# A change to a kernel

A Trainium2 kernel in Tile. Each change is traced through the code before it is run; then its result is given, and at the end why.

## The inputs

From the reference program:

~~~python
D_MODEL = 1024
BATCH = 1
SEQ = 512
DEPTH = 2
DEC_BATCH = 8
DEC_SEQ = 1
PAST_LEN = 1024
PAGE_SIZE = 128
N_A_LAYERS = DEPTH // 2
N_B_LAYERS = DEPTH - N_A_LAYERS
D_PLE = 256
EPS = 1e-6
D_RNN = (5 * D_MODEL) // 4
N_RG_BLOCKS = 16
RG_BLOCK = D_RNN // N_RG_BLOCKS
RG_CONV_W = 4
RG_C = 8.0
D_FF = 3 * D_MODEL
FFN_CONV_W = 3
HEAD_DIM = 64
N_HEADS = D_MODEL // HEAD_DIM
N_KV_HEADS = 2
HPG = N_HEADS // N_KV_HEADS
L_CMP = 32
D_CMP = 16
CMP_HIDDEN = 2 * HEAD_DIM
L_SLC = 64
N_SEL = 16
WINDOW = 512
Q_BLOCK = 128
ROPE_THETA = 10000.0
NEG = -1e30
kernel_name = 'hawk_nsa_yoco_decoder_step'
~~~

The reference program's inputs, by name, type and shape:

~~~text
x_prompt: float32 [1, 512, 1024]
x_sample: float32 [8, 1, 1024]
p_prompt: float32 [2, 1, 512, 256]
p_sample: float32 [2, 8, 1, 256]
cache_cmp_kv: float32 [80, 128, 2, 2, 64]
cache_slc_kv: float32 [80, 128, 2, 2, 64]
cache_win_kv: float32 [8, 512, 2, 2, 64]
state_rg_conv: float32 [1, 8, 3, 1280]
state_rg_h: float32 [1, 8, 1280]
state_ffn_conv: float32 [2, 8, 2, 6144]
page_table: int32 [8, 8]
g_mix: float32 [2, 1024]
g_ffn: float32 [2, 1024]
g_ple: float32 [2, 1024]
g_final: float32 [1024]
rg_w_in: float32 [1, 1024, 2560]
rg_conv_w: float32 [1, 4, 1280]
rg_conv_b: float32 [1, 1280]
rg_w_a: float32 [1, 16, 80, 80]
rg_b_a: float32 [1, 16, 80]
rg_w_x: float32 [1, 16, 80, 80]
rg_b_x: float32 [1, 16, 80]
rg_lambda: float32 [1, 1280]
rg_w_out: float32 [1, 1280, 1024]
g_kv: float32 [1024]
w_kv: float32 [1024, 768]
cmp_pos: float32 [32, 2, 64]
cmp_w1: float32 [2, 2048, 128]
cmp_b1: float32 [2, 128]
cmp_w2: float32 [2, 128, 64]
attn_w_qg: float32 [1, 1024, 1072]
attn_w_o: float32 [1, 1024, 1024]
ffn_w_up: float32 [2, 1024, 6144]
ffn_conv_w: float32 [2, 3, 6144]
ffn_conv_b: float32 [2, 6144]
ffn_w_down: float32 [2, 3072, 1024]
ple_w_in: float32 [2, 256, 1024]
ple_w_gate: float32 [2, 1024, 1024]
~~~

## The kernel

This version passes the check below. Parts that the changes do not touch are left out, as marked.

~~~python
from contextlib import ExitStack
import numpy as np
import concourse.bass as bass
import concourse.tile as tile
from concourse import mybir
from concourse._compat import with_exitstack
F32 = mybir.dt.float32
F32R = mybir.dt.float32r
BF = mybir.dt.bfloat16
I32 = mybir.dt.int32
AF = mybir.ActivationFunctionType
OP = mybir.AluOpType
# ... lines 13 to 15 left out
NP = 512
NS = 8
NT = NP + NS
HN = NT // 2
TC = 524
# ... lines 21 to 24 left out
T_BUFS = 59
W_BUFS = 8
RAW_BUFS = 3
CID, CRM, CG, CMD, CMC = 0, 128, 256, 384, 512
# ... lines 29 to 54 left out
    ang = (inv[p % 32][:, None] * pos[None, :]).astype(f)
    c[:, CCOS:CCOS + NT] = np.cos(ang)
    c[:, CSIN:CSIN + NT] = np.sin(ang)
    return c
VECS = (("g_mix", 16), ("g_ffn", 16), ("g_ple", 16), ("g_final", 8), ("g_kv", 8), ("rg_conv_w", 40),
        ("rg_conv_b", 10), ("rg_lambda", 10), ("rg_b_a", 10), ("rg_b_x", 10), ("cmp_b1", 2),
        ("ffn_conv_w", 288), ("ffn_conv_b", 96))
def gate_tiles(m):
    lo, hi = m * 128, m * 128 + 128
    b0, b1 = lo // 80, (hi - 1) // 80
    return sorted({k for b in range(b0, b1 + 1) for k in range(b * 80 // 128, (b * 80 + 79) // 128 + 1)})
GOFF = [sum(2 * len(gate_tiles(q)) * 128 for q in range(m)) for m in range(11)]
def pack(inputs):
    a = {n: np.ascontiguousarray(inputs[n]) for n in _INS}
    a["consts"] = constants()
    vec = np.concatenate([a[n].reshape(r, 128) for n, r in VECS])
    a["vecs"] = np.ascontiguousarray(vec.T)
    gates = np.zeros((128, GOFF[10]), np.float32)
    for m in range(10):
        ks = gate_tiles(m)
        lo, hi = m * 128, m * 128 + 128
        for gi, n in enumerate(("rg_w_a", "rg_w_x")):
            for ki, k in enumerate(ks):
                o = GOFF[m] + (gi * len(ks) + ki) * 128
                for b in range(lo // 80, (hi - 1) // 80 + 1):
                    c0, c1 = max(lo, b * 80), min(hi, b * 80 + 80)
                    p0, p1 = max(k * 128, b * 80), min(k * 128 + 128, b * 80 + 80)
                    if p0 < p1:
                        gates[p0 - k * 128:p1 - k * 128, o + c0 - lo:o + c1 - lo] = \
                            a[n][0, b, p0 - b * 80:p1 - b * 80, c0 - b * 80:c1 - b * 80]
    a["gates"] = gates
    hist = a["state_rg_conv"][0].reshape(8, 3, 10, 128).transpose(3, 1, 2, 0).reshape(128, 240)
    h0 = a["state_rg_h"][0].reshape(8, 10, 128).transpose(2, 1, 0).reshape(128, 80)
    a["rg_state"] = np.concatenate([hist, h0], 1)
    a["ffn_state"] = np.ascontiguousarray(
        a["state_ffn_conv"].reshape(2, 8, 2, 48, 128).transpose(0, 4, 2, 3, 1).reshape(2, 128, 768))
    for n in _PACKED:
        del a[n]
    return a
@with_exitstack
def kernel_body(ctx: ExitStack, tc: tile.TileContext, I, O):
    nc = tc.nc
    act, dve, pool, pe, sp = nc.scalar, nc.vector, nc.gpsimd, nc.tensor, nc.sync
    P = ctx.enter_context(tc.tile_pool(name="sb", bufs=1))
    scope = ctx.enter_context(ExitStack())
    PP = scope.enter_context(tc.tile_pool(name="ps", bufs=1, space=PSUM))
    pbuf = dict(mm=3, tr=2)
    def T(dt=F32):
        return P.tile([128, TC], dt, name="t", tag="t", bufs=T_BUFS)
    def W(dt=F32R):
        return P.tile([128, 1024], dt, name="w", tag="w", bufs=W_BUFS)
    def RAW():
        return P.tile([128, 2048], F32, name="raw", tag="raw", bufs=RAW_BUFS)
    def MM():
        return PP.tile([128, 2, 512], F32, name="mm", tag="mm", bufs=pbuf["mm"])
    def TR():
        return PP.tile([128, 512], F32, name="tr", tag="tr", bufs=pbuf["tr"])
    def SC():
        return PP.tile([128, 512], F32, name="sc", tag="sc", bufs=pbuf["sc"])
    def f32(ap):
        return ap.bitcast(F32)
# ... lines 116 to 119 left out
    def split(src, hi, lo, hi_eng=None, lo_eng=None):
        if hi_eng is None or hi_eng is act:
            act.activation(hi, src, AF.Copy)
        else:
            hi_eng.tensor_copy(hi, src)
        (lo_eng or dve).tensor_sub(lo, src, f32(hi))
    def splits(*items):
        for src, hi, lo in items:
            act.activation(hi, src, AF.Copy)
        for src, hi, lo in items:
            dve.tensor_sub(lo, src, f32(hi))
    def mm3(out, wh, wl, xh, xl, start, stop):
        pe.matmul(out, wh, xh, start=start, stop=False)
        pe.matmul(out, wh, xl, start=False, stop=False)
        pe.matmul(out, wl, xh, start=False, stop=stop)
    cst = P.tile([128, CCOS], F32, name="cst")
    x = P.tile([128, 8, NT], F32, name="x")
    vec = P.tile([128, 530], F32, name="vec")
    onesf = P.tile([128, 2], F32, name="onesf")
    ident = cst[:, CID:CID + 128]
    raws_x = [W(F32) for _ in range(4)] + [RAW()]
# ... lines 141 to 149 left out
    def x_block(tb):
        rows = 128 if tb < 4 else NS
        for q in range(0, 8, 4):
            ps = TR()
            for a in range(4):
                pe.transpose(ps[:, a * rows:(a + 1) * rows],
                             raws_x[tb][:rows, (q + a) * 128:(q + a + 1) * 128], ident[:rows, :rows])
            eng = act.copy if q and tb != 3 else dve.tensor_copy
            eng(x[:, q:q + 4, tb * 128:tb * 128 + rows], k3(ps[:, :4 * rows], 4))
    voff = {n: sum(r for _, r in VECS[:q]) for q, (n, _) in enumerate(VECS)}
# ... lines 160 to 162 left out
    sml = P.tile([128, 64], F32, name="sml")
    rgs = P.tile([128, 2, 10], F32, name="rgs")
    def rg_scales():
        lam = vec[:, voff["rg_lambda"]:voff["rg_lambda"] + 10]
        z, a, b, c = (sml[:, 10 * q:10 * q + 10] for q in range(4))
        dve.tensor_scalar(a, lam, -1.0, None, op0=OP.mult)
# ... lines 169 to 174 left out
        dve.tensor_scalar(c, b, 1.0 / 17, 1.0 / 15, op0=OP.mult, op1=OP.add)
# ... lines 176 to 180 left out
        dve.scalar_tensor_tensor(a, c, 2.0, a, op0=OP.mult, op1=OP.add)
        dve.tensor_scalar(rgs[:, 0, :], a, 4.0, None, op0=OP.mult)
        dve.tensor_scalar(rgs[:, 1, :], a, -8.0, None, op0=OP.mult)
    class Stream:
# ... lines 185 to 194 left out
        def ahead(self, limit=None):
# ... lines 196 to 198 left out
            while self.nsplit < top and len(self.live) < W_BUFS // 2:
# ... lines 200 to 202 left out
                src, k, m = v(raw)
                hi, lo = W(), W()
# ... lines 205 to 284 left out
    def half(ps, hf):
        return ps[hf] if isinstance(ps, tuple) else ps[:, hf, :]
    def emit_k(ps, h, l, ki, xh, xl, first, last, m=128):
        seq = ((h, xh), (h, xl), (l, xh))
        for q, (w, xx) in enumerate(seq):
            for hf in range(2):
                pe.matmul(half(ps, hf)[:m, 0:HN], w[:, ki, :m], xx[:, hf * HN:(hf + 1) * HN],
                          start=first and q == 0, stop=last and q == 2)
# ... lines 293 to 296 left out
    def dense(N, K, rhs, post, kouter=1, parts=1, m=128, n0=0, mid=None, at=None, alloc=None):
        n = n0
        while n < N:
            g = min(kouter if n == n0 else 1, N - n)
            us = [[ws.take() for _ in range(parts)] for _ in range(g)]
            pss = [(alloc or MM)() for _ in range(g)]
            kk = K // parts
            for step, (k, a) in enumerate(order(K, g)):
                h, l = us[a][k // kk][1]
                emit_k(pss[a], h, l, k % kk, rhs[k][0], rhs[k][1], k == 0, k == K - 1, m)
                key = k if g < 3 else step
                if at is not None and (g > 2 or a == g - 1) and key in at:
                    at[key]()
            if mid is not None:
                mid()
            for a in range(g):
                for u, _ in us[a]:
                    ws.done(u)
                post(n + a, pss[a])
            ws.ahead()
            at = None
            n += g
    class Norm:
        def __init__(self):
            self.acc, self.n = None, 0
        def add(self, xj):
            sq = T()
# ... lines 324 to 329 left out
        def rstd(self):
            acc = self.acc[:, :NT]
            ps = TR()
            for c in range(5):
                c0 = c * 128 if c < 4 else NT - 128
# ... lines 335 to 351 left out
        def bcast(self, y, c0=120):
# ... lines 353 to 375 left out
    def mul_halves(dst, ps, r, m=128):
# ... lines 377 to 379 left out
        for hf in range(2):
# ... lines 381 to 423 left out
    with tc.manual_schedule():
        sp.dma_start(ident, I["consts"][:, 0:128])
# ... lines 426 to 458 left out
        dense(1, 8, xg, lambda n, ps: xps.append(ps))
        dense(2, 8, xg, lambda n, ps: xps.append(ps), n0=1)
        ws.stop = 3
        dense(3, 8, xg, lambda n, ps: xps.append(ps), n0=2, at={1: lambda: rst.append(nm.bcast(y, 0))})
# ... lines 463 to 471 left out
    for k in range(3):
        dst = pre if k == 0 else tm2
        pool.tensor_mul(dst, hst[:, k], cw[:, k, :].unsqueeze(2).to_broadcast([128, 10, 8]))
# ... lines 475 to 477 left out
    pti = P.tile([128, 8], I32, name="pti")
    ptf = P.tile([128, 8], F32, name="ptf")
    idx = P.tile([128, 8], I32, name="idx")
# ... lines 481 to 485 left out
    dve.tensor_scalar(idx, ptf, 16.0, cst[:, CPM:CPM + 1], op0=OP.mult, op1=OP.add)
# ... lines 487 to 494 left out
    xcs = [None] * 10
# ... lines 496 to 505 left out
    def conv_xr():
        m, xr, xc = xq.pop(0)
        for d in (1, 2, 3):
            dve.scalar_tensor_tensor(xc[:, :NP], xr[:, 3 - d:3 - d + NP], V("rg_conv_w", (3 - d) * 10 + m),
                                     xc[:, :NP], op0=OP.mult, op1=OP.add)
        pool.tensor_add(xc[:, NP:NT], xc[:, NP:NT], pre[:, m, :])
        h, l = T(F32R), T(F32R)
        split(xc[:, :NT], h[:, :NT], l[:, :NT])
        xcs[m] = (h, l)
    for m in range(3):
        post_xr(m, xps[m])
    xps = None
    ws.ahead()
    rg_scales()
    dense(10, 8, xg, post_xr, n0=3)
    rr, xi, zz, aa, yh = {}, {}, {}, {}, [None] * 10
    def gates(m):
        ks = gate_tiles(m)
        nk = len(ks)
        u, (h, l) = ws.take()
        pr, pi = MM(), MM()
        for gi, ps in enumerate((pr, pi)):
            for ki, k in enumerate(ks):
                emit_k(ps, h, l, gi * nk + ki, xcs[k][0], xcs[k][1], ki == 0, ki == nk - 1)
        ws.done(u)
        r, i = T(), T()
        act.activation(halves(r[:, :NT]), pr[:, :, 0:HN], AF.Sigmoid, bias=V("rg_b_a", m))
        act.activation(halves(i[:, :NT]), pi[:, :, 0:HN], AF.Sigmoid, bias=V("rg_b_x", m))
        xc = T()
        pool.tensor_add(xc[:, :NT], f32(xcs[m][0][:, :NT]), f32(xcs[m][1][:, :NT]))
        pool.tensor_mul(i[:, :NT], i[:, :NT], xc[:, :NT])
        rr[m], xi[m] = r, i
        ws.ahead()
    def decay(m):
        r = rr[m][:, :NT]
# ... lines 541 to 543 left out
    def ratio(m):
        t, a = rr[m][:, :NT], aa[m][:, :NT]
        dve.scalar_tensor_tensor(a, a, 1.0, t, op0=OP.add, op1=OP.mult)
        dve.tensor_scalar(a, a, -1.0, 1.0, op0=OP.mult, op1=OP.add)
    def root(m):
        act.activation(rr[m][:, :NT], rr[m][:, :NT], AF.Sqrt)
    def drive(m):
        t, a, u = rr[m][:, :NT], aa[m][:, :NT], xi[m][:, :NT]
        dve.scalar_tensor_tensor(t, a, 1.0, t, op0=OP.add, op1=OP.mult)
        pool.memset(t[:, 0:1], 1.0)
        (dve if m % 3 == 2 else pool).tensor_mul(u, t, u)
    def scan(m):
        h, a, u = rr[m], aa.pop(m)[:, :NT], xi.pop(m)[:, :NT]
        dve.tensor_tensor_scan(h[:, :NP], a[:, :NP], u[:, :NP], 0.0, op0=OP.mult, op1=OP.add)
# ... lines 558 to 562 left out
    def gated(m):
        z = zz[m][:, :NT]
        (dve if m > 6 else pool).tensor_mul(z, z, rr.pop(m)[:, :NT])
    def out_split(m):
        h, l = T(F32R), T(F32R)
        split(zz.pop(m)[:, :NT], h[:, :NT], l[:, :NT])
        yh[m] = (h, l)
    def y_unit(m, mid):
        def post(_, ps):
            z = zz[m] = T()
            evac_scaled(z[:, :NT], ps, rstd)
        dense(1, 8, xg, post, mid=mid)
    SLOTS = ["e0 e1 r0 e2 r1 e3 r2", "e4 r3 e5 r4 e6 r5", "e7 r6 e8 r7 e9 r8 r9",
             "s0 s1 d0 s2 d1 s3 d2 c0 s4 d3 c1 s5 d4 c2", "s6 d5 c3 s7 d6 c4 s8 s9 d7 c5 g0 g1 g2 g3",
             "d8 c6 d9 c7 g4 p0 c8 p1 c9", "o0 p2 o1 p3 g5 o2", "o3 p4 o4 p5 g6", "o5 p6 o6 g7", "p7 o7 g8",
             "p8 o8 g9 p9 o9"]
    STEP = dict(e=decay, r=ratio, s=root, d=drive, c=scan, g=gelu, p=gated, o=out_split)
    def slot(i):
        for w in SLOTS[i].split():
            STEP[w[0]](int(w[1:]))
    with tc.manual_schedule():
        for m in range(10):
            gates(m)
            if m:
                xcs[m - 1] = None
            else:
                conv_xr()
        for m in range(10):
            y_unit(m, lambda: slot(m))
        slot(10)
    xcs = None
    xg = None
    def state_rows(stash, nr, dst):
        w = nr * 10
        ps = TR()
        tc.keep_in_program_order(pe.transpose(ps[:w, 0:128], stash.rearrange("p r m -> p (r m)"), ident))
        t = T()
        act.copy(t[:w, 0:128], ps[:w, 0:128])
        for r in range(nr):
            sp.dma_start(dst(r), t[r * 10:(r + 1) * 10, 0:128])
    def rows10(ap):
        return ap.rearrange("(m p) -> m p", p=128)
    def ple_load(i):
        t = [T() for _ in range(3)]
# ... lines 607 to 611 left out
    def ple_in(t):
        ph, pl = [T(F32R) for _ in range(2)], [T(F32R) for _ in range(2)]
        for a in range(2):
            for col, blocks in ((0, [(t[q // 2][:, (q % 2) * 256 + a * 128:(q % 2) * 256 + (a + 1) * 128], 128)
                                     for q in range(4)]),
                                (NP, [(t[2][:NS, a * 128:(a + 1) * 128], NS)])):
                ps = TR()
                n = 0
                for src, rows in blocks:
                    pe.transpose(ps[:, n:n + rows], src, ident[:rows, :rows])
                    n += rows
                split(ps[:, :n], ph[a][:, col:col + n], pl[a][:, col:col + n])
        return list(zip(ph, pl))
    def pin_units(pt):
        res = []
        for g in range(2):
            u, (h, l) = ws.take()
            for n in range(4):
                ps = MM()
                for k in range(2):
                    emit_k(ps, h[:, :, n * 128:(n + 1) * 128], l[:, :, n * 128:(n + 1) * 128], k,
                           pt[k][0], pt[k][1], k == 0, k == 1)
                t = T()
                act.copy(halves(t[:, :NT]), ps[:, :, 0:HN])
# ... lines 636 to 640 left out
    def into_x(gname, goff, nm, out):
        def post(n, ps):
            xn = x[:, n, :]
            dve.tensor_add(halves(xn), halves(xn), ps[:, :, 0:HN])
            if nm is not None:
# ... lines 646 to 648 left out
    def ffn_state(i):
        a, b = T(), T()
        for k, t in enumerate((a, b)):
# ... lines 652 to 654 left out
            pool.tensor_mul(v, v, w.unsqueeze(2).to_broadcast([128, 48, 8]))
# ... lines 656 to 659 left out
    def ffn(i, xg, nmr, pv, nm, xgn):
        st = k3(T()[:, 0:480], 10)
        tiles, hh, pt = {}, {}, []
        def half(j, ps):
            up, t = T(), T()
            pool.memset(up[:, 0:2], 0.0)
            evac_scaled(up[:, 2:2 + NT], ps, nmr.r)
            pool.tensor_copy(st[:, :, j], up[:, NP:NP + 10])
            act.activation(t[:, :NT], up[:, 2:2 + NT], AF.Identity, scale=V("ffn_conv_w", 144 * i + 96 + j), bias=V("ffn_conv_b", 48 * i + j))
            for d in (1, 2):
                dve.scalar_tensor_tensor(t[:, :NP], up[:, 2 - d:2 - d + NP], V("ffn_conv_w", 144 * i + (2 - d) * 48 + j),
                                         t[:, :NP], op0=OP.mult, op1=OP.add)
            pool.tensor_add(t[:, NP:NT], t[:, NP:NT], pv[:, j, :])
            return t
        def post(q, ps, j):
            tiles[q] = half(j + 24 * q, ps)
            if q:
# ... lines 677 to 680 left out
                split(a, h[:, :NT], l[:, :NT])
# ... lines 682 to 703 left out
    def ffn_state_out(i, st):
        for q0, n in ((0, 4), (4, 1)):
# ... lines 706 to 711 left out
            for q in range(n):
                for e in range(2):
                    r = 2 * (q0 + q) + e
                    dst = O["ffn_conv_prompt"][i, 0, r] if r < 2 else O["ffn_conv_sample"][i, r - 2, 1]
                    sp.dma_start(dst.rearrange("(m p) -> m p", p=128),
                                 t[e * 48:(e + 1) * 48, q * 128:(q + 1) * 128])
    def ple_tail(n, after):
        dve.tensor_add(x[:, n, :], x[:, n, :], zs.pop(n)[:, :NT])
        after(n)
    def ple(i, xg, nmr, pin, after, n0=0, N=8):
# ... lines 722 to 730 left out
        dense(N, 8, xg, post, kouter=3, n0=n0, at=nmr.hooks(11, 19))
# ... lines 732 to 739 left out
    dense(4, 10, yh, p, parts=2, kouter=2)
# ... lines 741 to 743 left out
    dense(8, 10, yh, p, parts=2, n0=4)
# ... lines 745 to 754 left out
    w1h = [[T(F32R) for _ in range(4)] for _ in range(2)]
    w1l = [[T(F32R) for _ in range(4)] for _ in range(2)]
    def w1(j, k):
        a = slice((k % 4) * 128, (k % 4 + 1) * 128)
# ... lines 759 to 763 left out
    def w1_split(j, q0, q1):
        for q in range(q0, q1):
            split(w1r[j][:, q * 512:(q + 1) * 512], w1h[j][q][:, 0:512], w1l[j][q][:, 0:512])
    posr = T()
    sp.dma_start(posr[:32, 0:128], I["cmp_pos"].rearrange("l j d -> l (j d)"))
    ps = TR()
    pe.transpose(ps[:, 0:32], posr[:32, 0:128], ident[:32, :32])
    posf = P.tile([128, 2, 16], F32, name="posf")
    poshl = P.tile([128, 2, 16, 2], F32R, name="poshl")
# ... lines 773 to 778 left out
    bias = P.tile([128, 2, 3], F32, name="bias")
    rmat = cst[:, CRM:CRM + 128]
    kv, R = [None] * 6, {}
    KV = (2, 3, 4, 5, 0, 1)
    def cmp_bias():
        ps = TR()
        for j in range(2):
            for k in range(16):
                for q, w in enumerate(w1(j, k)):
# ... lines 788 to 790 left out
        act.copy(brow[0:2, 0:256], ps[0:2, 0:256])
        return brow
    def cmp_bias_t(brow):
        ps = TR()
        for j in range(2):
            pe.transpose(ps[:, 2 * j:2 * j + 2], brow[0:2, j * 128:(j + 1) * 128], ident[:2, :2])
# ... lines 797 to 801 left out
        t = kv[KV[n]] = T()
        evac_scaled(t[:, :NT], ps, R["r"])
    def TR2():
        return TR(), TR()
    def OB():
        return PP.tile([128, 512], F32, name="o", tag="o", bufs=pbuf["o"])
    qps = [0]
# ... lines 809 to 819 stand in the diff
        dve.tensor_add(rot[:, :NT], rot[:, :NT], tmp[:, :NT])
        return rot
    vst = [[T(F32R), T(F32R)] for _ in range(2)]
    def vstack(br, tb, src):
        dst = vst[br][tb // 2].rearrange("p n -> p n")[:, 0:512].rearrange("p (t g s d) -> p t g s d", t=2, g=2, s=2)
        split(k3(src, 2), dst[:, tb % 2, :, 0, :], dst[:, tb % 2, :, 1, :])
    def kv_rows(tb):
        ps, t = TR(), T()
        c0 = tb * 128
        for q in range(4):
            pe.transpose(ps[:, q * 128:(q + 1) * 128], kv[2 + q][:, c0:c0 + 128], ident)
        act.copy(t[:, 0:512], ps)
        for q, name in enumerate(("slc_kv_prompt", "win_kv_prompt")):
            sp.dma_start(O[name][0, c0:c0 + 128].rearrange("t j g d -> t (j g d)"), t[:, q * 256:(q + 1) * 256])
# ... lines 834 to 836 left out
    def kv_rows_sample():
        ps = TR()
        for q in range(4):
            pe.transpose(ps[:NS, q * 128:(q + 1) * 128], kv[2 + q][:, NP:NT], ident)
        act.copy(kvs[:NS, 0:512], ps[:NS, :])
        sp.dma_start(O["slc_kv_sample"].rearrange("b t j g d -> (b t) (j g d)"), kvs[:NS, 0:256])
        sp.dma_start(wso[:, 511, :], kvs[:NS, 256:512])
        for t in svf:
            dve.tensor_copy(k3(t[64:72, 0:512], 4), kvs[:NS, 128:256].unsqueeze(1).to_broadcast([NS, 4, 128]))
        split(kv[2][:, NP:NT], knh, knl)
    def cmp_rows(tb):
        ps, t = TR(), T()
        c0, rows = (tb * 128, 128) if tb < 4 else (NP, NS)
        for q in range(2):
            pe.transpose(ps[:rows, q * 128:(q + 1) * 128], kv[q][:, c0:c0 + rows], ident)
        dve.tensor_copy(t[:rows, 0:256], ps[:rows, 0:256])
        dst = (O["cmp_kv_prompt"][0, c0:c0 + 128].rearrange("t j g d -> t (j g d)") if tb < 4
               else O["cmp_kv_sample"].rearrange("b t j g d -> (b t) (j g d)"))
        sp.dma_start(dst, t[:rows, 0:256])
    knh, knl = P.tile([128, 8], F32R, name="knh"), P.tile([128, 8], F32R, name="knl")
    skh, skl = T(F32R), T(F32R)
    svf = [T() for _ in range(2)]
    for t in svf:
        pool.memset(t[:64, 0:512], 0.0)
    for t in (skh, skl):
        pool.memset(f32(t[:, 0:512]), 0.0)
    kch, kcl = P.tile([128, 2, 64], F32R, name="kch"), P.tile([128, 2, 64], F32R, name="kcl")
    vcp = [T(F32R) for _ in range(2)]
    groups = [(0, 1, 2), (3, 4, 5), (6, 7, NS)]
    NB = 6
    NH = 63 * NB
    raws, gts, fls, hids, hps = {}, {}, {}, {}, {}
    def s1_raw(gr, q):
        if gr < 3 and groups[gr][q] < NS:
            raws[gr, q] = gather(I["cache_cmp_kv"], groups[gr][q])
    def s1_rows(gr, j, q):
        raw = raws[gr, q]
        for g in range(2):
            t = T()
            (act.copy if g else dve.tensor_copy)(k3(t[:, 0:512], 8), raw[:, :, j, g * 64:(g + 1) * 64])
            gts.setdefault((gr, j), []).append(t)
        if j:
            raws.pop((gr, q))
            s1_raw(gr + 1, q)
    def prompt_t(j, i, hv_, lv_):
        for o in (hv_, lv_):
            dve.memset(f32(o[:, :, 32:64, 4:6]), 0.0)
        for g in range(2):
            src = kv[j][g * 64:(g + 1) * 64, 0:NP].rearrange("p (q t r) -> p t q r", t=2, r=8)
            for r in range(2):
                ho, lo = (o[r * 64:(r + 1) * 64, :, 0:32, 4 + g] for o in (hv_, lv_))
                split(src[:, :, :, 2 * i + r], ho, lo)
    def s1_t(gr, j, i):
        h, l = W(), W()
        hv_, lv_ = (q[:, 0:128 * NB].rearrange("p (t q b) -> p t q b", t=2, b=NB) for q in (h, l))
        for b0, n in ((0, 4), (4, 2)):
            if len(gts[gr, j]) == b0:
                prompt_t(j, i, hv_, lv_)
                break
            ps = TR()
            for b in range(n):
                pe.transpose(ps[:, b * 128:(b + 1) * 128], gts[gr, j][b0 + b][:, i * 128:(i + 1) * 128], ident)
            src = ps[:, 0:n * 128].rearrange("p (b q t) -> p t q b", b=n, t=2)
            split(src, hv_[:, :, :, b0:b0 + n], lv_[:, :, :, b0:b0 + n])
# ... lines 901 to 903 left out
    def s1_m(gr, j, i):
        if j == 0 and i == 0:
            hps[gr] = MM()
        ps = hps[gr][:, j, 0:NH]
        h, l = fls.pop((gr, j, i))
        for n, (t, off) in enumerate(((0, 0), (0, 1), (1, 0), (1, 1))):
            wh, wl = w1(j, off * 8 + t * 4 + i)
            c0 = t * 64 * NB + off * NB
            xh, xl = h[:, c0:c0 + NH], l[:, c0:c0 + NH]
            pe.matmul(ps, wh, xh, start=i == 0 and n == 0, stop=False)
            pe.matmul(ps, wh, xl, start=False, stop=False)
            pe.matmul(ps, wl, xh, start=False, stop=i == 3 and n == 3)
# ... lines 916 to 922 left out
    def s1_out(gr, alloc=None):
# ... lines 924 to 926 left out
        ns, b0 = len(seqs), seqs[0]
        ps = (alloc or MM)()
# ... lines 929 to 989 left out
    xgm = []
    with tc.manual_schedule():
# ... lines 992 to 995 left out
        dense(2, 8, xgk, post_kv, kouter=2,
              at={4: root_k, 5: lambda: w1_split(0, 0, 2), 6: seq(bcast_k, lambda: w1_split(0, 2, 4))})
        scope.close()
        PP = scope.enter_context(tc.tile_pool(name="ps", bufs=1, space=PSUM))
        pbuf = dict(mm=2, tr=4)
        s1_raw(0, 0)
        dense(3, 8, xgk, post_kv, n0=2, at={3: lambda: rope_kv(2), 4: lambda: w1_split(1, 0, 2)})
        dense(4, 8, xgk, post_kv, n0=3, at={3: lambda: rope_kv(4), 4: lambda: w1_split(1, 2, 4)})
# ... lines 1004 to 1006 left out
        dense(5, 8, xgk, post_kv, n0=4)
        for q in range(3):
            s1_rows(0, 0, q)
        dense(6, 8, xgk, post_kv, n0=5, at={4: lambda: s1_t(*steps[0]), 6: lambda: s1_t(*steps[1])})
# ... lines 1011 to 1018 left out
        for n in range(len(steps)):
# ... lines 1020 to 1022 left out
            for r in ROWS.get(n, ()):
# ... lines 1024 to 1034 left out
            if 15 <= n < 23:
                j = n - 15
                xgm.append(make_xg(x[:, j, :], V("g_mix", 8 + j)))
# ... lines 1038 to 1044 left out
        PP = scope.enter_context(tc.tile_pool(name="ps", bufs=1, space=PSUM))
        pbuf = dict(sc=3, tr=4, o=1)
        dense(1, 8, xgm, post_g, m=48, at={2: lambda: ws.ahead(ws.nsplit + 1), 4: lambda: s1_out(2, TR2)}, alloc=QP)
# ... lines 1048 to 1052 left out
        dve.tensor_scalar(rstd8[:, :NT], rstd[:, :NT], 0.125, None, op0=OP.mult)
    gq = P.tile([128, 4, 16, 3], F32, name="gq")
    gs = P.tile([NS, 48], F32, name="gs")
    g128 = P.tile([128, 3], F32, name="g128")
    gcv = P.tile([128, 4, 16], F32, name="gcv")
    def gate_t():
        ps = TR()
        for tb in range(4):
            pe.transpose(ps[:, tb * 48:(tb + 1) * 48], gz[:48, tb * 128:(tb + 1) * 128], ident[:48, :48])
        pe.transpose(ps[:NS, 192:240], gz[:48, NP:NT], ident[:48, :48])
        act.copy(gq.rearrange("p t h c -> p t (h c)"), k3(ps[:, 0:192], 4))
        act.copy(gs, ps[:NS, 192:240])
        for b in range(NS):
            sp.dma_start(g128[16 * b:16 * b + 16, :], gs[b:b + 1, :].rearrange("p (h c) -> p h c", c=3))
        dve.tensor_mul(gcv, gq[:, :, :, 0], cst[:, CVAL:CVAL + 4].unsqueeze(2).to_broadcast([128, 4, 16]))
    cb = T(BF)
    idb, mdb, mcb = (cb[:, q * 128:(q + 1) * 128] for q in range(3))
    dve.tensor_copy(idb, ident)
    dve.tensor_copy(mdb, cst[:, CMD:CMD + 128])
    dve.tensor_copy(mcb, cst[:, CMC:CMC + 128])
    def qstack(src, e):
        t = T(F32R)
        a, o = slice(e * 64, (e + 1) * 64), slice((1 - e) * 64, (2 - e) * 64)
        act.activation(t[a, :NP], src[a, :NP], AF.Copy)
        pool.tensor_sub(t[o, :NP], src[a, :NP], f32(t[a, :NP]))
        return t
    pcT = {}
    def cmp_quad(qd):
        g = qd // 2
        ps = TR()
        sv = ps.rearrange("p (i h c) -> p i h c", i=4, h=4)
        pe.matmul(sv, idb, k3(mcb, 4).unsqueeze(2).to_broadcast([128, 4, 4, 32]), start=True, stop=False)
        for i in range(4):
            for p in range(2):
                h, l = (q[:, i * 128:(i + 1) * 128] for q in qst[2 * qd + p])
# ... lines 1088 to 1092 left out
    def cmp_soft(qd, ps):
        pr = T()
        p16 = k3(pr[:, 0:512], 16)
        s16 = P.tile([128, 3, 16], F32, name="s16", tag="s16", bufs=2)
        dve.tensor_reduce(s16[:, 0, :], k3(ps, 16), AX.X, OP.max, negate=True)
        dve.tensor_tensor(p16, k3(ps, 16), s16[:, 0, :].unsqueeze(2).to_broadcast([128, 16, 32]), op=OP.add)
# ... lines 1099 to 1101 left out
        dve.tensor_mul(k3(s16[:, 2, :], 4), k3(s16[:, 2, :], 4), gcv[:, :, 4 * qd:4 * qd + 4])
        pool.tensor_mul(p16, p16, s16[:, 2, :].unsqueeze(2).to_broadcast([128, 16, 32]))
        return pr
    def cmp_t(qd, pr):
        pt = TR()
        for i in range(4):
            pe.transpose(pt[:, i * 128:(i + 1) * 128], pr[:, i * 128:(i + 1) * 128], ident)
# ... lines 1109 to 1117 stand in the diff
        if n == 0:
            gate_t()
        else:
            after_q(n - 1, TR2)
        if n == 6:
            for q in range(6):
                qpt.append(W() if q < 4 else T(F32R))
                pool.memset(f32(qpt[q][:, 0:1024 if q < 4 else 128]), 0.0)
# ... lines 1126 to 1135 stand in the diff
            cq[n // 2] = cmp_soft(n // 2, cmp_quad(n // 2))
            if n > 1:
                cmp_t(n // 2 - 1, cq.pop(n // 2 - 1))
    kst, k0 = {}, {}
    def kstack(g, br, part=None):
        s = kv[2 + 2 * br][g * 64:(g + 1) * 64, :NP]
        own, oth = (slice(q * 64, (q + 1) * 64) for q in (g, 1 - g))
        if not part:
# ... lines 1144 to 1149 left out
        if part != 0:
            act.activation(h[oth, :NP], s, AF.Copy)
            dve.tensor_sub(l[oth, :NP], s, f32(h[own, :NP]))
            for q in range(2):
                c = q * 256 + br * 128
                pool.tensor_copy(k0[g][:, c:c + 128], f32(kst[br, g][q][:, 0:128]))
    def bq(t, b):
        return t[:, b * 128:(b + 1) * 128]
    st8 = P.tile([128, 24], F32, name="st8")
    mk = P.tile([128, 4, 16], F32, name="mk")
# ... lines 1160 to 1183 stand in the diff
        kw = kws[b] = T()
        sp.dma_start(k3(kw[:, 0:512], 4), cwk[b].rearrange("(p r) c -> p r c", r=4)[:, :, 0:128])
        sp.dma_start(kw[0:1, 0:128], kvs[b:b + 1, 256:384])
    def sample_s(b, part):
        kh, kl, wh, wl = prev[0]
        for q in range(0 if part else 2):
            a = slice(q * 512, (q + 1) * 512)
            mm3(ps_sl[q], bq(qrh, b), bq(qrl, b), kh[:, a], kl[:, a], b == 0, b == NS - 1)
# ... lines 1192 to 1204 stand in the diff
        a = slice(which * 64, which * 64 + 64)
        split(sq[:, a], sqh[:, a], sql[:, a])
    def sample_c():
        for b in range(NS):
            kb = [q[:, b * 64:(b + 1) * 64] for q in (skh, skl)]
            mm3(ps_c[:, 0:64], bq(qch, b), bq(qcl, b), kb[0], kb[1], b == 0, b == NS - 1)
    def sample_cs():
        pool.memset(pc[:, 0:64], 0.0)
        dve.tensor_reduce(col(0), ps_c[:, 0:63], AX.X, OP.max, negate=True)
        act.activation(pc[:, 0:63], ps_c[:, 0:63], AF.Exp, bias=col(0), accum_out=col(1))
        dve.reciprocal(col(2), col(1))
        dve.tensor_scalar(pc[:, 0:63], pc[:, 0:63], col(2), None, op0=OP.mult)
    def sample_i():
        ps = TR()
        pe.matmul(ps[:, 0:64], cst[:, CG:CG + 128], pc[:, 0:64], start=True, stop=True)
# ... lines 1220 to 1224 left out
                          AX.X, OP.add)
        dve.tensor_reduce(col(3), mk[:, 0, 0:14], AX.X, OP.min)
        blkid = cst[:, CBLK:CBLK + 14]
        dve.scalar_tensor_tensor(mk[:, 1, 0:14], mk[:, 0, 0:14], col(3), blkid, op0=OP.is_equal, op1=OP.mult)
        dve.tensor_reduce(col(4), mk[:, 1, 0:14], AX.X, OP.max)
        dve.memset(mk[:, 2, :], 0.0)
        dve.tensor_scalar(mk[:, 2, 1:15], blkid, col(4), NEG, op0=OP.is_equal, op1=OP.mult)
# ... lines 1232 to 1244 stand in the diff
        return res
    PS = {}
    def sample_p(part):
        if part == 0:
            ps = TR()
# ... lines 1250 to 1260 stand in the diff
    def v_load(n):
        if n < NS:
            b = VORD[n]
            if b not in svs:
                svs[b] = gather(I["cache_slc_kv"], b)
            vw = vws[b] = T()
            sp.dma_start(k3(vw[:, 0:512], 4), cwk[b].rearrange("(p r) c -> p r c", r=4)[:, :, 128:256])
            sp.dma_start(vw[0:1, 0:128], kvs[b:b + 1, 384:512])
    def sample_v(n, part):
        b = VORD[n]
        a = slice(b * 16, (b + 1) * 16)
        sv, vw = svs[b], vws[b]
        items = [(PS["c"][:72, a], svf[b // 4][:72, (b % 4) * 128:(b % 4 + 1) * 128])]
        items += [(PS["w"][r][:, a], vw[:, r * 128:(r + 1) * 128]) for r in range(4)]
        items += [(PS["s"][r][:, a], sv[:, r, 1, :]) for r in range(8)]
        ps = TR()
        items = items[part * 13 // VN:(part + 1) * 13 // VN]
        for q, (p, v) in enumerate(items):
            pe.matmul(ps[:, 0:16], v, p, start=q == 0, stop=q == len(items) - 1)
        o = PS["o"][:, a]
        def out():
            if part:
                dve.tensor_add(o, o, ps[:, 0:16])
            else:
                act.copy(o, ps[:, 0:16])
        later.append(out)
        if part == VN - 1:
            del svs[b], vws[b]
            v_load(n + 3)
    osm = P.tile([128, 8, 8], F32, name="osm")
    osh, osl = P.tile([128, 8, 8], F32R, name="osh"), P.tile([128, 8, 8], F32R, name="osl")
    def sample_o():
        ov = k3(PS["o"][:, 0:128], 8)
        for g in range(2):
            for e in range(2):
                s = ov[g * 64:(g + 1) * 64, :, 8 * g:8 * g + 8].rearrange("p b (j e) -> p e j b", e=2)[:, e]
                act.copy(osm[e * 64:(e + 1) * 64, 4 * g:4 * g + 4, :], s)
        split(osm, osh, osl)
        PS.clear()
# ... lines 1300 to 1302 left out
    def scores(h, i):
# ... lines 1304 to 1306 left out
        if i < 2:
            ps = TR() if h < 2 else SC()
# ... lines 1309 to 1316 left out
            pe.matmul(sv[:, :, i * 128:n], idb, mdb.unsqueeze(1).to_broadcast([128, 2, 128]), start=False, stop=True)
            P_[h, i] = [sv[:, 0, :], sv[:, 1, :]], sv
        else:
            pss = [SC(), SC()]
            for br in range(2):
                for q in range(2):
                    pe.matmul(pss[br][:, 0:n], l, kst[br, g][q][:, 0:n], start=q == 0, stop=False)
                pe.matmul(pss[br][:, i * 128:n], idb, mdb, start=False, stop=True)
            P_[h, i] = [q[:, 0:n] for q in pss], None
    def maxima(h, i):
        sv, both = P_[h, i]
        s = P.tile([128, 4, 2], F32, name="sm", tag="sm", bufs=8)
        if both is not None:
# ... lines 1330 to 1364 left out
        ps = TP[br] = TR()
# ... lines 1366 to 1372 left out
        ps = TP.pop(br)
# ... lines 1374 to 1408 left out
        qr[p] = None
# ... lines 1410 to 1423 left out
    def wo_split(q):
        c, v, last = ws.units[ws.nsplit]
        src = v(ws.raws[c])[0][:, (q % 2) * 4:(q % 2) * 4 + 4, :]
        h, l = (k3(T(F32R)[:, 0:512], 4) for _ in range(2))
        split(src, h, l)
        wo.append((h, l))
        if q % 2:
            ws.nsplit += 1
            ws.used += 1
            if last:
                del ws.raws[c]
# ... lines 1435 to 1437 left out
    def wo_mm(a, js):
        while len(wps) <= a:
            wps.append([SC() if 2 * len(wps) + hf < 3 else TR() for hf in range(2)])
        for j in js:
            h, l = wo[2 * a + j // 4]
            for q, (w, xx) in enumerate(((h, 0), (h, 1), (l, 0))):
                for hf in range(2):
                    pe.matmul(wps[a][hf][:, 0:HN], w[:, j % 4, :], OT[j][xx][:, hf * HN:(hf + 1) * HN],
                              start=j == 0 and q == 0, stop=j == 7 and q == 2)
    def attend(k):
# ... lines 1448 to 1465 left out
        if later:
            later.pop(0)()
        for f in extra.get(k, ()):
# ... lines 1469 to 1471 left out
        if ok(a + 1):
# ... lines 1473 to 1476 left out
            if (hn, i) == (0, 3):
                qs_.pop(0)
            if (a + 1) % 4 == 3 and a > 3:
                qs_.pop(hn)
            if (a + 1) % 4 == 0 and 0 < a < 59:
                hq = (a + 1) // 4 + 1
                qs_[hq] = qstack(qr[hq // 2], hq % 2)
# ... lines 1484 to 1503 left out
        for n, js in WOK.get(k, ()):
# ... lines 1505 to 1511 left out
    dense(7, 8, xgm, post_q, alloc=QP)
    def post_q7(n, ps):
        t = qt[7] = T()
        evac_scaled(t[:, :NT], ps, rstd8)
        qst[7] = T(F32R), T(F32R)
        act.activation(qst[7][0][:, :NP], t[:, :NP], AF.Copy)
        dve.tensor_copy(sq[:, 56:64], t[:, NP:NT])
# ... lines 1519 to 1544 stand in the diff
                sample_k(b + 2)
            sample_s(b, 0)
            if b >= 6:
                attend(2 * b - 17)
            sample_s(b, 1)
# ... lines 1550 to 1557 stand in the diff
                qs_[b - 3] = qstack(qr[0], b - 3)
        qrh = qrl = prev = None
        ps_n = TR()
        mm3(ps_n[:, 0:8], qah[:, 0:128], qal[:, 0:128], knh, knl, True, True)
        qah = qal = None
        qpt.clear()
        maskb = cst[:, CMB:CMB + 8]
        sl, pw = [T(), T()], T()
        def slc_mask(q):
            dve.tensor_tensor(sl[q][:, 0:512].rearrange("p (r k e) -> p r k e", r=4, e=8),
                              ps_sl[q].rearrange("p (r k e) -> p r k e", k=16, e=8),
                              mk[:, 2, :].unsqueeze(1).unsqueeze(3).to_broadcast([128, 4, 16, 8]), op=OP.add)
        def win_exp():
            dve.tensor_reduce(col(11), ps_w, AX.X, OP.max, negate=True)
            act.activation(pw[:, 0:512], ps_w, AF.Exp, bias=col(11), accum_out=col(12))
        def slc_new():
            dve.tensor_mul(mk[:, 3, 0:8], ps_n[:, 0:8], maskb)
            dve.tensor_reduce(col(5), mk[:, 3, 0:8], AX.X, OP.add)
        def slc_max(q):
            dve.tensor_reduce(col(6 + 8 * q), sl[q][:, 0:512], AX.X, OP.max)
        def slc_top():
            dve.tensor_tensor(col(6), col(6), col(14), op=OP.max)
            dve.tensor_tensor(col(6), col(6), col(5), op=OP.max)
            dve.tensor_scalar(col(7), col(6), -1.0, None, op0=OP.mult)
        def slc_exp(q):
            act.activation(sl[q][:, 0:512], sl[q][:, 0:512], AF.Exp, bias=col(7), accum_out=col(8 + 7 * q))
            if q:
                act.activation(col(9), col(5), AF.Exp, bias=col(7))
# ... lines 1586 to 1599 stand in the diff
            f()
        extra.update({-1: [slc_new], 2: [lambda: slc_max(0)], 3: [lambda: slc_max(1), slc_top], 4: [lambda: slc_exp(0), win_scale], 5: [lambda: slc_exp(1)], 6: [slc_sum, slc_scale]})
        for u in range(-1, NU + 6):
            attend(u)
            if u == -1:
                for n in range(3):
                    v_load(n)
# ... lines 1607 to 1610 left out
        for a in range(3):
            for hf in range(2):
                xc = x[:, a, hf * HN:(hf + 1) * HN]
                dve.tensor_add(xc, xc, wps[a][hf][:, 0:HN])
# ... lines 1615 to 1621 left out
    PP = scope.enter_context(tc.tile_pool(name="ps", bufs=1, space=PSUM))
    pbuf = dict(mm=3, tr=2)
    pvf = ffn_state(1)
    dense(8, 8, OT, into_x("g_ffn", 8, nm, xgn), n0=3)
# ... lines 1626 to 1640 left out
    def final_t(n, halves_=(0, 1)):
# ... lines 1642 to 1647 left out
        q, a = n // 4, slice((n % 4) * 128, (n % 4 + 1) * 128)
        ps = TR()
        for h in halves_:
            for tb in (2 * h, 2 * h + 1):
                pe.transpose(ps[:, tb * 128:(tb + 1) * 128], t[:, tb * 128:(tb + 1) * 128], ident)
        if 1 in halves_:
            ps2 = ps if len(halves_) == 1 else TR()
            pe.transpose(ps2[:, 0:128], t[:, NT - 128:NT], ident)
        for h in halves_:
            for tb in range(2):
                (act.copy if n % 2 or len(halves_) == 1 else dve.tensor_copy)(yw[h, q][tb][:, a], ps[:, h * 256 + tb * 128:h * 256 + (tb + 1) * 128])
        if 1 in halves_:
            (dve.tensor_copy if n % 2 else act.copy)(ys[q][:, a], ps2[:, 0:128])
    pin1 = pins.pop()
    ple(1, xgp, nmr, pin1, after1, 0, 6)
    zq, sqs, ones_ps, ones_mm = {}, {}, {}, []
    def last_mm(u, ps, hf, at=None):
        c0, c1 = hcols[hf]
        h, l = u[1]
        for k in range(8):
            for q, (w, xx) in enumerate(((h, xgp[k][0]), (h, xgp[k][1]), (l, xgp[k][0]))):
                pe.matmul(ps[:, hf, 0:c1 - c0], w[:, k, :], xx[:, c0:c1], start=k == 0 and q == 0, stop=k == 7 and q == 2)
            if at is not None and k in at:
                at[k]()
    def last_post(n, ps, hf):
        c0, c1 = hcols[hf]
        if n not in zq:
            zq[n], sqs[n], fin[n] = T(), T(), T()
        z, xc = zq[n][:, c0:c1], x[:, n, c0:c1]
        dve.tensor_mul(z, ps[:, hf, 0:c1 - c0], nmr.r[:, c0:c1])
        act.activation(z, z, AF.Sigmoid)
        dve.tensor_mul(z, z, pin1[n][:, c0:c1])
        dve.tensor_add(xc, xc, z)
        act.activation(sqs[n][:, c0:c1], xc, AF.Square)
        if n == 7 and hf:
            last_ones(7, 1)
        act.activation(fin[n][:, c0:c1], xc, AF.Copy, scale=V("g_final", n))
    def last_ones(n, hf):
        if n == 6:
            if hf == 0:
                ones_mm.append(MM())
            ones_ps[hf] = ones_mm[0][:, hf, 0:10]
        for s in ((nmf.acc, sqs[6]) if n == 6 else (sqs[7],)):
            for q, c in enumerate((0, 1) if hf == 0 else (2, 3, 4)):
                c0 = c * 128 if c < 4 else NT - 128
                pe.matmul(ones_ps[hf][:, 2 * q:2 * q + 2], s[:, c0:c0 + 128], onesf,
                          start=s is nmf.acc and q == 0, stop=n == 7 and q == 1 + hf)
# ... lines 1695 to 1706 left out
    with tc.manual_schedule():
        us = [ws.take() for _ in range(2)]
        pss = [MM() for _ in range(2)]
# ... lines 1710 to 1743 left out
def kernel(**inputs):
# ... lines 1745 to 1748 left out
    I = {n: nc.dram_tensor("in_" + n, a.shape, mybir.dt.from_np(a.dtype), kind="ExternalInput").ap()
         for n, a in arrays.items()}
    O = {n: nc.dram_tensor("out_" + n, s, F32, kind="ExternalOutput").ap() for n, s in _OUTS}
# ... lines 1752 to 1755 left out
~~~

## The check

Each version is built for the chip and then run in the instruction-level simulator with its race detector on. The run must end, and the outputs must be finite and agree with the reference within bounds. A version can fail by a data race, a semaphore race, a deadlock, NaN or inf, wrong values, a read of memory that it has not written, or a refusal by the build. The simulator fills memory that was never written with NaN and refuses most reads of bytes that still belong to an earlier tile. Tile gives a tile its slot at its first write; tiles of one tag take their slots in the order in which the code first writes them, while other ready work may be reordered; a deadlock over slots is found when the kernel is built.

## Change 1, to the kernel above

~~~diff
--- before.py
+++ after.py
@@ -809,11 +809,16 @@
     def QP():
         qps[0] += 1
         return (SC(), SC()) if qps[0] % 2 else (SC(), OB())
-    def rope(src, alloc=None):
+    def rope(src, alloc=None, hl=None):
         ps = (alloc or MM)()
         rot = T()
         for hf in range(2):
-            pe.matmul(half(ps, hf)[:, 0:HN], rmat, src[:, hf * HN:(hf + 1) * HN], start=True, stop=True)
+            a = slice(hf * HN, (hf + 1) * HN)
+            if hl is None:
+                pe.matmul(half(ps, hf)[:, 0:HN], rmat, src[:, a], start=True, stop=True)
+            else:
+                for q in range(2):
+                    pe.matmul(half(ps, hf)[:, 0:HN], rmr, hl[q][:, a], start=q == 0, stop=q == 1)
         tmp = T()
         pool.tensor_mul(rot[:, :NT], src[:, :NT], cosT[:, :NT])
         mul_halves(tmp[:, :NT], ps, sinT)
@@ -1109,9 +1114,11 @@
         h, l = T(F32R), T(F32R)
         split(pt, h[:, :NP], l[:, :NP])
         pcT[qd] = (h, l)
+    rmr = P.tile([128, 128], F32R, name="rmr")
+    dve.tensor_copy(rmr, rmat)
     qt, qr, qst, cq, qs_ = {}, [None] * 8, {}, {}, {}
     misc = T()
-    pc, pn, dgs = misc[:, 0:64], misc[:, 64:72], misc[:, 128:384]
+    pc, pn = misc[:, 0:64], misc[:, 64:72]
     sq = T()
     qpt = []
     def post_q(n, ps):
@@ -1126,10 +1133,10 @@
         t = qt[n] = T()
         evac_scaled(t[:, :NT], ps, rstd8)
         qst[n] = T(F32R), T(F32R)
-        split(t[:, :NP], qst[n][0][:, :NP], qst[n][1][:, :NP])
+        split(t[:, :NT], qst[n][0][:, :NT], qst[n][1][:, :NT])
     def after_q(n, alloc=None):
         t = qt.pop(n)
-        r = qr[n] = rope(t, alloc)
+        r = qr[n] = rope(t, alloc, qst[n])
         for which, src in ((0, t), (1, r)):
             dve.tensor_copy(sq[:, which * 64 + n * 8:which * 64 + n * 8 + 8], src[:, NP:NT])
         if n % 2:
@@ -1160,24 +1167,27 @@
     def col(i):
         return st8[:, i:i + 1]
     svs, prev = {}, []
-    def sample_k(b):
-        gt = raws.pop(b)
-        kw = kws.pop(b)
-        kh, kl = W(), W()
-        wh, wl = T(F32R), T(F32R)
-        pss = []
-        for q in range(3):
-            ps = TR()
+    kps = {}
+    def sample_kt(b):
+        gt, kw = raws.pop(b), kws.pop(b)
+        kps[b] = [TR() for _ in range(3)]
+        for q, ps in enumerate(kps[b]):
             for r in range(4):
                 src = gt[:, 4 * q + r, 0, :] if q < 2 else kw[:, r * 128:(r + 1) * 128]
                 pe.transpose(ps[:, r * 128:(r + 1) * 128], src, ident)
-            dst = [t[:, q * 512:(q + 1) * 512] for t in (kh, kl)] if q < 2 else [wh[:, 0:512], wl[:, 0:512]]
-            split(ps, *dst)
         if b + 3 < NS:
             sample_load(b + 3)
         else:
             svs[b] = gt
+    def sample_ke(b):
+        kh, kl = W(), W()
+        wh, wl = T(F32R), T(F32R)
+        for q, ps in enumerate(kps.pop(b)):
+            split(ps, *([t[:, q * 512:(q + 1) * 512] for t in (kh, kl)] if q < 2 else [wh[:, 0:512], wl[:, 0:512]]))
         prev.append((kh, kl, wh, wl))
+    def sample_k(b):
+        sample_kt(b)
+        sample_ke(b)
     kws = {}
     def sample_load(b):
         raws[b] = gather(I["cache_slc_kv"], b)
@@ -1192,13 +1202,13 @@
         if part:
             prev.pop(0)
             mm3(ps_w, bq(qrh, b), bq(qrl, b), wh[:, 0:512], wl[:, 0:512], b == 0, b == NS - 1)
-    def qpad(which, part, bstride, t):
+    def qpad(which, part, bstride, t, copy=None):
         for g in range(2):
             for e in range(2):
                 v = t[g * 64:(g + 1) * 64, 8 * g + e:8 * g + e + 1]
                 dst = bass.AP(tensor=v.tensor, offset=v.offset, ap=[[v.ap[0][0], 64], [bstride, 8], [2, 4]])
                 s = f32(part[e * 64:(e + 1) * 64, which * 64 + 32 * g:which * 64 + 32 * g + 32])
-                act.copy(dst, s.rearrange("p (j b) -> p b j", b=8))
+                (copy or act.copy)(dst, s.rearrange("p (j b) -> p b j", b=8))
         return t
     sqh, sql = T(F32R), T(F32R)
     def sq_split(which):
@@ -1232,13 +1242,13 @@
         dve.tensor_scalar(pc[:, 0:63], pc[:, 0:63], g128[:, 0:1], None, op0=OP.mult)
     for b in range(3):
         sample_load(b)
-    def ptiles(src, n, dg):
+    def ptiles(src, n):
         res = []
         for q in range(n // 4):
             ps = TR()
             for r in range(4):
                 c = (4 * q + r) * 128
-                pe.matmul(ps[:, r * 128:(r + 1) * 128], src[:, c:c + 128], dg, start=True, stop=True)
+                pe.transpose(ps[:, r * 128:(r + 1) * 128], src[:, c:c + 128], ident)
             t = T()
             act.copy(t[:, 0:512], ps)
             res += [t[:, r * 128:(r + 1) * 128] for r in range(4)]
@@ -1250,11 +1260,11 @@
             pe.transpose(ps[:72, 0:128], misc[:, 0:72], ident)
             PS["c"] = T()
             act.copy(PS["c"][:72, 0:128], ps[:72, 0:128])
-            PS["w"] = ptiles(pw, 4, dgs[:, 128:256])
+            PS["w"] = ptiles(pw, 4)
             PS["o"] = T()
         else:
             q = part - 1
-            PS["s"] = PS.get("s", []) + ptiles(sl[q], 4, dgs[:, 0:128])
+            PS["s"] = PS.get("s", []) + ptiles(sl[q], 4)
     later, extra = [], {}
     VORD = (5, 6, 7, 0, 1, 2, 3, 4)
     vws = {}
@@ -1519,26 +1529,23 @@
         dve.tensor_sub(qst[7][1][:, :NP], t[:, :NP], f32(qst[7][0][:, :NP]))
         sq_split(0)
     with tc.manual_schedule():
-        dense(8, 8, xgm, post_q7, n0=7, at={2: lambda: after_q(6, TR2), 4: lambda: sample_k(0)}, alloc=QP)
-        sample_k(1)
+        dense(8, 8, xgm, post_q7, n0=7, at={2: lambda: sample_k(0), 4: lambda: after_q(6, TR2)}, alloc=QP)
+        sample_kt(1)
         xgm.clear()
         rstd8 = rstd = gz = None
         qr[7] = rope(qt.pop(7), QP)
         cosT = sinT = None
         dve.tensor_copy(sq[:, 120:128], qr[7][:, NP:NT])
-        qch, qcl = qpad(0, sqh, 144, qpt[0]), qpad(0, sql, 144, qpt[1])
+        sq_split(1)
+        qrh, qrl = qpad(1, sqh, 144, qpt[2]), qpad(1, sql, 144, qpt[3])
+        qch, qcl = qpad(0, sqh, 144, qpt[0], pool.tensor_copy), qpad(0, sql, 144, qpt[1], pool.tensor_copy)
         ps_w, ps_c = SC(), SC()
         ps = cmp_quad(3)
         qst.clear()
+        sample_ke(1)
         sample_c()
-        sq_split(1)
-        qrh, qrl = qpad(1, sqh, 144, qpt[2]), qpad(1, sql, 144, qpt[3])
         cq[3] = cmp_soft(3, ps)
-        cmp_t(2, cq.pop(2))
-        sample_cs()
-        sample_k(2)
-        qah, qal = qpad(1, sqh, 16, qpt[4]), qpad(1, sql, 16, qpt[5])
-        qch = qcl = skh = skl = sqh = sql = sq = None
+        qch = qcl = skh = skl = None
         ps_sl = SC(), SC()
         for b in range(NS):
             if b and b + 2 < NS:
@@ -1550,8 +1557,17 @@
             if b >= 6:
                 attend(2 * b - 16)
             if b == 0:
+                sample_k(2)
+            if b == 0:
+                cmp_t(2, cq.pop(2))
+                sample_cs()
+            if b == 1:
                 sample_i()
+            if b == 3:
                 cmp_t(3, cq.pop(3))
+            if b == 4:
+                qah, qal = qpad(1, sqh, 16, qpt[4], pool.tensor_copy), qpad(1, sql, 16, qpt[5], pool.tensor_copy)
+                sqh = sql = sq = None
             if b in (1, 2):
                 kstack(0, b - 1)
             if b in (3, 4):
@@ -1586,14 +1602,15 @@
         def win_scale():
             dve.reciprocal(col(13), col(12))
             dve.tensor_mul(col(13), col(13), g128[:, 2:3])
-            dve.tensor_scalar(dgs[:, 128:256], ident, col(13), None, op0=OP.mult)
+            pool.tensor_mul(pw[:, 0:512], pw[:, 0:512], col(13).to_broadcast([128, 512]))
         def slc_sum():
             dve.tensor_add(col(8), col(8), col(9))
             dve.tensor_add(col(8), col(8), col(15))
             dve.reciprocal(col(10), col(8))
             dve.tensor_mul(col(10), col(10), g128[:, 1:2])
         def slc_scale():
-            dve.tensor_scalar(dgs[:, 0:128], ident, col(10), None, op0=OP.mult)
+            for q in range(2):
+                pool.tensor_mul(sl[q][:, 0:512], sl[q][:, 0:512], col(10).to_broadcast([128, 512]))
             dve.tensor_mul(col(9), col(9), col(10))
             dve.tensor_scalar(pn[:, 0:8], maskb, col(9), None, op0=OP.mult)
         for f in (lambda: slc_mask(0), lambda: slc_mask(1), win_exp,):
~~~

### Trace

1. Hunks in the diff's order.
- `rope` gains `hl`. With it, each half takes two matmuls with `rmr` into the same PSUM half.
- `rmr` is a new [128,128] F32R tile, 512 bytes per partition, and `dgs` disappears from `misc`.
- `post_q` splits `:NT` rather than `:NP`, and `after_q` passes `qst[n]`.
- `sample_k` becomes `sample_kt` (three `TR` tiles, 12 transposes) plus `sample_ke` (W and T tiles, splits).
- `qpad` gains a copy engine.
- `ptiles` drops `dg` and transposes with `ident`, and `sample_p` follows.
- The block around `post_q7` is reordered. `sample_cs`, `cmp_t(2)`, `sample_k(2)`, `sample_i`, `cmp_t(3)` and the `qah` pads move inside the loop over `b`, touching tags `sc`, `tr`, `w` and `t`.
- `win_scale` and `slc_scale` scale `pw` and `sl` on `pool`.

2. Does `rope` with `hl` read written bytes? `rmr` is written by `dve.tensor_copy(rmr, rmat)` before any `post_q`. The second half reads `hl[q][:, 260:520]`, and `split(t[:, :NT], ...)` now covers 520 columns of a 524-wide tile. `start=q == 0, stop=q == 1` gives one two-matmul group per half. The halves come from `TR2`, two separate tiles and so two banks, so neither group clears the other's bits. The one call that would lack columns 512 to 519 is for `n = 7`, where `post_q7` writes only `:NP`; that call is `rope(qt.pop(7), QP)`, `hl` is None, and it uses `rmat` on the fp32 tile. Closed.

3. Is `qst[6]` present in `after_q(6, TR2)`? `post_q(6)` writes it, and `qst.clear()` stands after `cmp_quad(3)`. The new position at step 4 still precedes `post_q7`, whose `sq_split(0)` needs `sq[:, 48:56]`. That holds.

4. Is the pool copy in `qpad` legal? Source `sqh`/`sql` and destinations `qpt` are all in SBUF, so the rule that GpSimd cannot touch PSUM is met. With bstride 144 the last column is 9 + 7·144 + 6 = 1023 of 1024; with bstride 16 it is 9 + 112 + 6 = 127 of 128. The destinations were zeroed by `pool.memset`. The Trainium skill warns that consecutive Pool instructions do not order different Q7 cores. Here the pool copies overwrite what a pool memset wrote, and the semaphores between them come from Tile's own tracking.

5. Scaling. Formerly a matmul of `src` against a diagonal of `col(13)` gave the transpose with each source row scaled. Now `pool.tensor_mul(pw, pw, col(13).to_broadcast(...))` scales the rows in place and a plain transpose follows. The algebra is the same. `slc_scale` multiplies both `sl` tiles by `col(10)` before `dve.tensor_mul(col(9), col(9), col(10))`. `misc[:, 0:72]` is all that the `part == 0` transpose reads, and `pc`, `pn` still cover it. No value fault appears.

6. `TR` slots, 4 of them. `sample_kt(1)` holds 3, `rope(…, QP)` uses `sc` and `o`, and `cmp_quad(3)` takes the fourth. `sample_ke(1)` then drains three and `cmp_soft(3, ps)` the last. No wait loops back here, since `cmp_quad` needs only rope 6's old tile, already read by `mul_halves`.

7. `W` slots, 8: `qpt[0..3]`, `kh`/`kl` for b = 0 and b = 1. `sample_k(2)` now comes after both `sample_s(0, ·)` and `sample_c`, so slots of `qpt[0]`, `qpt[1]` or of b = 0 can be freed by earlier instructions. This is easier than before.

8. `SC` slots: `pbuf = dict(sc=3, tr=4, o=1)`, eight banks in all. The tiles named are `ps_w, ps_c = SC(), SC()` and `ps_sl = SC(), SC()`: four tiles for three slots. The earlier `SC` tiles are the pair of unit 7 and the one of `rope(7)`; their readers, `evac_scaled` and `mul_halves`, are already in the code above. A slot is taken at first write, so the first writes matter:
- `sample_c()` writes `ps_c[:, 0:64]`: first slot.
- b = 0, `sample_s(0, 0)` writes `ps_sl[0]` and `ps_sl[1]`: second and third slots.
- b = 0, `sample_s(0, 1)` writes `ps_w`: a fourth tile, which needs one of the three back.
`ps_sl` is accumulated until b = 7 and read by `slc_mask` after the loop. Only `ps_c` can leave.

9. Who reads `ps_c` last? `sample_cs`, through `dve.tensor_reduce(col(0), ps_c[:, 0:63], ...)` and `act.activation(pc[:, 0:63], ps_c[:, 0:63], ...)`. Before the change it stood before the loop, ahead of all four writes in question. After the change it is called under `if b == 0:` behind `sample_s(b, 1)`. So the first matmul on `ps_w` waits for readers that are written later.

10. Could those readers, being on other engines, still run ahead? Between them stand `sample_k(2)` and `cmp_t(2, ...)`. Queue by queue at b = 0:
- PE: `ps_sl` matmuls, `ps_w` matmuls, 12 transposes of `sample_kt(2)`, transposes of `cmp_t(2)`.
- ACT: `split` copies of `sample_ke(2)`, the copy of `cmp_t(2)`, then the Exp on `ps_c`.
- DVE: subtractions of the same splits, then the reduction of `ps_c`.
The region is under `tc.manual_schedule()`, and the skill gives ScalarE and VectorE strict FIFO queues, with matmuls in program order. The `ps_w` matmul waits for the release of `ps_c`; that waits for ACT and DVE to pass the splits; the splits wait for transposes that stand behind the `ps_w` matmul on PE. The cycle is closed.

11. Can another SC slot rescue it? `attend` first runs at b = 6 and releases nothing here. `OB` has its own tag. `ps_w` has no earlier write: `cmp_quad(3)` uses `TR()`, and `sample_c` names only `ps_c`. The dependence stands even if a slot is assigned at build in written order, because the release then lies after the request.

12. Remaining places. The `qah` pads at b = 4 precede their only use after the loop, and `sq_split(1)` precedes every `qpad(1, ...)`. `cmp_t(3)` at b = 3 follows `cmp_soft(3, ps)`. The longer lives of `sq`, `sqh`, `sql` press on tag `t`, whose full count is not printed. The whole SBUF total cannot be formed either; growth is 512 bytes.

13. Weighing: values and engine rules hold in the printed lines. The `sc` tag needs four tiles at once in three slots, with the release of `ps_c` behind the first write of `ps_w`, on every schedule that keeps the written order. The forecast is a deadlock over slots, found when the kernel is built.

Verdict before the run: it deadlocks (chance of passing: 4 in 100).

### Result

The version deadlocked.

~~~text
DeadlockException: Deadlock detected!
Tile sc_10726 (needed by I-10805, InstMatmult from kernel.py::132) is waiting for a slot of tag 'sc' (without tag= or offset=, a tile's tag is its name) of pool 'ps' (bufs=3); all of that tag's slots are held by sc_10727, sc_10797, sc_10798.
Tile raw_10823 (needed by I-10826, InstDMACopy from kernel.py::489) is waiting for a slot of tag 'raw' (without tag= or offset=, a tile's tag is its name) of pool 'sb' (bufs=3); all of that tag's slots are held by raw_10604, raw_10690, raw_9906.
If the tiles on a line above must be live at the same time, raise bufs= for their tag or give some of them another tag.
  line 1769, in kernel: with tile.TileContext(nc) as tc:
~~~

## Trying a fix

Steps 8 to 10 found it: waiting `sc_10726` is `ps_w`, `sc_10727` is `ps_c`, and `sc_10797`, `sc_10798` are `ps_sl`. Likely `raw_10823` is the load behind `sample_kt(2)`, blocked by the same PE stall. `sample_cs()` must precede `sample_s(0, 1)`.

~~~diff
--- before.py
+++ after.py
@@ -1546,4 +1546,5 @@
         sample_c()
         cq[3] = cmp_soft(3, ps)
+        sample_cs()
         qch = qcl = skh = skl = None
         ps_sl = SC(), SC()
@@ -1561,5 +1562,4 @@
             if b == 0:
                 cmp_t(2, cq.pop(2))
-                sample_cs()
             if b == 1:
                 sample_i()
~~~

The readers of `ps_c` now depend only on `sample_c()` and on work written before the loop, so its slot comes back before `ps_w` is first written. No tile is added. `sample_i()` still follows the writes of `pc`. The risk is a hidden wait on tag `t`, since `sq`, `sqh` and `sql` live until b = 4 and the full count is not printed; a pass is more likely than not. Chance of passing: 80 in 100.

The patched version passed the check.

The run confirms that moving `sample_cs()` alone cures the build deadlock, and that the feared wait on tag `t` does not arise; the patched version was not run on a chip. It gives up one part of the change: the softmax of the compressed scores no longer stands behind the matmuls of b = 0. `cmp_t(2, ...)` and `sample_k(2)` stay in the loop. The try is inexact about `sq`: its last use is `sq_split(1)`, ahead of the loop, and only `sqh` and `sql` are still read at b = 4.

## Why change 1 failed

The rule that decides the case is the statement on Tile under "The check": a tile gets its slot at its first write, and tiles of one tag are first written in the order of the code. So a tile's last reader must be able to run before the write that needs its slot. Before the change, `sample_cs()` stood ahead of the loop and so protected these lines, although four `SC` tiles were named for three slots.

On a chip. The build stops while the instructions are being ordered, so no program exists and nothing reaches a chip.

The trace in hindsight. The forecast was right, by the right cause. Steps 8 to 10 decided it.

Step 9 is false in "ahead of all four writes in question": the earlier `sample_cs` followed `sample_c`, which writes `ps_c`, so it stood ahead of three, the two `ps_sl` tiles and `ps_w`.

Step 1 is false where it says that `sample_i` and `cmp_t(3)` move inside the loop over `b`. Both already stood there under `if b == 0:`, and the change only moves them to b = 1 and b = 3.

Step 12 is false in giving `sq` a longer life. Its last use is `sq_split(1)`, which the change moves earlier, ahead of `sample_c()`; the name is only set to None later. `sqh` and `sql` do live longer, since the `qah` and `qal` pads read them at b = 4.

The trace did not name the second blocked tag, `raw`; with `sample_cs()` moved and nothing done to `raw`, the patched version passed, so that wait was a consequence. Step 12 left tag `t` uncounted, and the patched version shows that it holds. Its outputs also agree with the reference, which bears out the values of steps 2 and 5.

To carry over. When a change moves the last use of a tile, list the tag's tiles by first write and check that this use can still run before the first write that needs its slot. It cannot if it waits, through its data or through the order kept in its engine's queue, for work that stands behind that write.
